# A change to a kernel

A Trainium2 kernel in Tile. Each change is traced through the code before it is run; then its result is given, and at the end why.

## The inputs

From the reference program:

~~~python
D_MODEL = 1024
BATCH = 1
SEQ = 512
DEPTH = 2
GROUP_WIDTH = D_MODEL // 4
MIX_WIDTH = 4 * GROUP_WIDTH
FOX_HEADS = 4
FOX_HEAD_DIM = GROUP_WIDTH // FOX_HEADS
Q_BLOCK = 128
GLA_HEADS = 4
GLA_DV = GROUP_WIDTH // GLA_HEADS
GLA_DK = GLA_DV // 2
GLA_GATE_RANK = 16
GLA_GATE_TAU = 16.0
GLA_CHUNK = 64
MLA_HEADS = 4
MLA_NOPE_DIM = 64
MLA_ROPE_DIM = 32
MLA_V_DIM = GROUP_WIDTH // MLA_HEADS
MLA_Q_LORA = 256
MLA_KV_LORA = 128
ROPE_THETA = 10000.0
SSM_D_INNER = GROUP_WIDTH
SSM_HEAD_DIM = 64
SSM_HEADS = SSM_D_INNER // SSM_HEAD_DIM
SSM_GROUPS = 2
SSM_STATE = 128
SSM_CONV = 4
SSM_CHUNK = 128
SSM_CONV_DIM = SSM_D_INNER + 2 * SSM_GROUPS * SSM_STATE
FFN_HIDDEN = -(-8 * D_MODEL // (3 * 256)) * 256
EPS = 1e-6
IN_COLS = sum(IN_SPLITS)
kernel_name = "hybrid_fox_gla_mla_ssd_block"
~~~

The reference program's inputs, by name, type and shape:

~~~text
x: float32 [1, 512, 1024]
positions: int32 [1, 512]
norm1: float32 [2, 1024]
w_in: float32 [2, 1024, 3000]
fox_f_bias: float32 [2, 4]
gla_gate_w2: float32 [2, 16, 128]
gla_gate_b: float32 [2, 128]
gla_out_norm: float32 [2, 64]
mla_q_norm: float32 [2, 256]
mla_w_uq: float32 [2, 256, 384]
mla_kv_norm: float32 [2, 128]
mla_w_ukv: float32 [2, 128, 512]
ssm_conv_w: float32 [2, 4, 768]
ssm_conv_b: float32 [2, 768]
ssm_dt_bias: float32 [2, 4]
ssm_A_log: float32 [2, 4]
ssm_D: float32 [2, 4]
ssm_norm: float32 [2, 256]
w_out: float32 [2, 1024, 1024]
norm2: float32 [2, 1024]
w_gate: float32 [2, 1024, 2816]
w_up: float32 [2, 1024, 2816]
w_down: float32 [2, 2816, 1024]
final_norm: float32 [1024]
~~~

## The kernel

This version passes the check below. Parts that the changes do not touch are left out, as marked.

~~~python
import numpy as np
import concourse.bass as bass
import concourse.tile as tile
from concourse import mybir
AF = mybir.ActivationFunctionType
ALU = mybir.AluOpType
F32 = mybir.dt.float32
F32R = mybir.dt.float32r
I32 = mybir.dt.int32
PSUM = bass.MemoryType.PSUM
P = 128
T = 512
NB = T // P
D = 1024
KC = D // P
HID = 2816
HC = HID // P
EPS = 1e-6
FQ, FK, FV, FF = 0, 256, 512, 768
GQ, GK, GV, GR, GG = 772, 900, 1028, 1284, 1540
MCQ, MCKV, MKR = 1556, 1812, 1940
SZ, SXBC, SDT = 1972, 2228, 2996
NEG = -1.0e30
TAU = 16.0
AHEAD = 2
RAWS, PARTS = 2, 3
LOOKAHEAD = 2
RATE_F, RATE_M, RATE_S, RATE_G = 2, 2, 1, 2
WARM = 12
FRONT_COLS = (GR, GR + 128, SZ, SZ + 128) + tuple(SXBC + 128 * j for j in range(6))
RINGS = dict(a=8, b=8, c=8, l=8, rg=2, m=2, gv=2, fv=2, as_=2, at=2, g=4, f=6)
ACT_SET = "natural_log_exp_and_others"
HID_PARTS = ((0, 8), (8, 15), (15, 22))
def _rope_inv():
    return np.float32(10000.0) ** (-(np.arange(16, dtype=np.float32) / np.float32(16.0)))
def _consts():
    c = np.zeros((P, 2), np.float32)
    d = np.arange(P) % 32
    c[:, 0] = _rope_inv()[d % 16]
    c[:, 1] = np.where(d < 16, -1.0, 1.0)
    return c
def _pieces():
    full = 6.283185307179586476925286766559
    rest, out = full, []
    for bits in (8, 8, 8, 24):
        m, e = np.frexp(rest)
        q = np.floor(m * 2.0 ** bits) / 2.0 ** bits * 2.0 ** e
        out.append(float(np.float32(q)))
        rest = rest - out[-1]
    return out
def trunk(tc, I, out, depth=2, dbg=None):
    nc = tc.nc
    PE, V, S, G = nc.tensor, nc.vector, nc.scalar, nc.gpsimd
    def blk(i, n=P):
        return slice(i * n, (i + 1) * n)
    from contextlib import ExitStack
    with ExitStack() as es:
        pool = lambda name, bufs=1, **k: es.enter_context(tc.tile_pool(name=name, bufs=bufs, **k))
        cp = pool("const")
        xp = pool("resid")
        ap = pool("act", bufs=8)
        wp = pool("weights", bufs=3)
        sp = pool("small", bufs=1)
        mp = pool("mix", bufs=1)
        pj = pool("psum_proj", bufs=2, space=PSUM)
        pm = pool("psum_mix", bufs=4, space=PSUM)
        pa = pool("psum_acc", bufs=2, space=PSUM)
        def ps_proj(name):
            return pj.tile([P, T], F32, tag="pj", name=name)
        def ps_mix(name):
            return pm.tile([P, T], F32, tag="pm", name=name)
        def ps_acc(name):
            return pa.tile([P, T], F32, tag="pa", name=name)
        def tmp(tag, name, cols=T, dt=F32, parts=P):
            return mp.tile([parts, cols], dt, tag=tag, bufs=RINGS[tag], name=name)
        xb = [[], []]
        def load_x(half):
            for b in range(NB):
                t = tmp("a", f"x_{b}_{half}")
                nc.sync.dma_start(t, I["x"][0, blk(b), blk(half, T)])
                xb[half].append(t)
        load_x(0)
        prn = tmp("f", "prn", P, parts=32)
        for src, r0 in (("norm1", 0), ("norm2", 16)):
            nc.scalar.dma_start(prn[r0:r0 + 16, :], I[src].rearrange("l (k p) -> (l k) p", p=P))
        pcn = cp.tile([P, 32], F32, name="pcn")
        pcv = cp.tile([P, 82], F32, name="pcv")
        col = lambda i: pcn[:, i:i + 1] if i < 32 else pcv[:, i - 32:i - 31]
        ones = cp.tile([P, P], F32, name="ones")
        V.memset(ones, 1.0)
        onec = ones[:, 0:1]
        ident = cp.tile([P, P], F32, name="ident")
        G.affine_select(ident, ones, pattern=[[-1, P]], compare_op=ALU.is_equal, fill=0.0, base=0,
                        channel_multiplier=1)
        pps = ps_mix("pps")
        for _ in range(WARM):
            PE.matmul(pps[:, P:2 * P], lhsT=ones, rhs=ones, start=True, stop=True)
        PE.transpose(pps[:, 0:32], prn, ident[0:32, 0:32])
        gains = V.tensor_copy(pcn, pps[:, 0:32])
        S.preload_act_table_set(ACT_SET)
        tri = cp.tile([P, P], F32, name="tri")
        G.affine_select(tri, ones, pattern=[[1, P]], compare_op=ALU.is_ge, fill=0.0, base=0,
                        channel_multiplier=-1)
        zeros = tmp("f", "zeros", P)
        V.memset(zeros, 0.0)
        maskT = cp.tile([P, P], F32, name="maskT")
        G.affine_select(maskT, zeros, pattern=[[1, P]], compare_op=ALU.is_ge, fill=NEG, base=0,
                        channel_multiplier=-1)
        maskA = cp.tile([P, T], F32, name="maskA")
        V.memset(maskA, 0.0)
        G.affine_select(maskA[:, 384:512], zeros, pattern=[[-1, P]], compare_op=ALU.is_ge, fill=-NEG, base=0,
                        channel_multiplier=1)
        ones_h = cp.tile([P, P], F32, name="ones_h")
        V.memset(ones_h, 0.0)
        V.memset(ones_h[0:64, 0:64], 1.0)
        V.memset(ones_h[64:128, 64:128], 1.0)
        gmask = cp.tile([P, 64], I32, name="gmask")
        for half in range(2):
            V.tensor_copy(gmask[blk(half, 64)], tri[blk(half, 64), blk(half, 64)])
        sel = cp.tile([40, 4, P], F32R, name="sel")
        for h in range(4):
            V.tensor_tensor(sel[:, h, :], ident[0:40, 4 + h:5 + h].broadcast_to((40, P)),
                            ident[0:40, 36 + h:37 + h].broadcast_to((40, P)), op=ALU.add)
        def load_vectors():
            prow = tmp("f", "prow", P)
            for r0, src in ((0, I["ssm_conv_w"].rearrange("l t (k p) -> (l t k) p", p=P)),
                            (48, I["ssm_conv_b"].rearrange("l (k p) -> (l k) p", p=P)),
                            (60, I["gla_gate_b"]),
                            (62, I["mla_q_norm"].rearrange("l (k p) -> (l k) p", p=P)),
                            (66, I["mla_kv_norm"]),
                            (68, I["ssm_norm"].rearrange("l (k p) -> (l k) p", p=P)),
                            (72, I["final_norm"].rearrange("(k p) -> k p", p=P))):
                n = src.shape[0]
                nc.scalar.dma_start(prow[r0:r0 + n, :], src)
            for half in range(2):
                nc.scalar.dma_start(prow[80:82, blk(half, 64)], I["gla_out_norm"])
            ps = ps_mix("ppv")
            PE.transpose(ps[:, 0:82], prow[0:82], ident[0:82, 0:82])
            V.tensor_copy(pcv, ps[:, 0:82])
        bc = cp.tile([P, 2, 16], F32, name="bc")
        for i, nm in enumerate(("fox_f_bias", "ssm_dt_bias", "ssm_A_log", "ssm_D")):
            nc.gpsimd.dma_start(bc[:, :, 4 * i:4 * i + 4], I[nm].unsqueeze(0).broadcast_to((P, 2, 4)))
        rc = cp.tile([P, 2], F32, name="rc")
        dcol = cp.tile([P, 2, 2], F32, name="dcol")
# ... lines 145 to 148 left out
        gsgn = cp.tile([P, 8], F32, name="gsgn")
        V.memset(gsgn[:, 0:4], -1.0)
        V.memset(gsgn[:, 4:8], 1.0)
        gbias = cp.tile([P, 2, 8], F32, name="gbias")
        gfac = cp.tile([P, 2, 8], F32, name="gfac")
# ... lines 154 to 157 left out
        cs = cp.tile([P, T], F32, name="cs")
        def rope_tables():
            ang, kk, ab = tmp("g", "ang"), tmp("g", "kk"), tmp("g", "ab")
            posi = tmp("g", "posi", T, I32)
            nc.gpsimd.dma_start(posi, I["positions"].broadcast_to((P, T)))
            nc.gpsimd.dma_start(rc, I["rope_const"])
            V.tensor_copy(ang, posi)
            V.tensor_scalar(ang, ang, rc[:, 0:1], None, op0=ALU.mult)
            V.tensor_scalar(kk, ang, float(1.0 / (2.0 * np.pi)), 12582912.0, op0=ALU.mult, op1=ALU.add)
            V.tensor_scalar(kk, kk, -12582912.0, None, op0=ALU.add)
            for c in _pieces():
                V.scalar_tensor_tensor(ang, kk, -c, ang, op0=ALU.mult, op1=ALU.add)
            pi = float(np.nextafter(np.float32(np.pi), np.float32(0)))
            V.tensor_scalar(ang, ang, pi, -pi, op0=ALU.min, op1=ALU.max)
            V.scalar_tensor_tensor(ab, ang, -1.0, ang, op0=ALU.mult, op1=ALU.max)
            V.tensor_scalar(ab, ab, -1.0, float(np.pi / 2), op0=ALU.mult, op1=ALU.add)
            S.activation(cs[64:96], ab[64:96], AF.Sin)
            S.activation(cs[96:128], ang[96:128], AF.Sin)
            V.tensor_scalar(cs[96:128], cs[96:128], rc[96:128, 1:2], None, op0=ALU.mult)
            V.memset(cs[0:64], 1.0)
        class Weights:
            def __init__(self):
                self.queue, self.ready, self.n = [], [], 0
            def add(self, load, nk, ncol, pack=None):
                self.queue.append((load, nk, ncol, pack))
            def fetch(self):
                load, nk, ncol, pack = self.queue.pop(0)
                i, n = self.n, nk * ncol
                self.n += 1
                raw = wp.tile([P, 1024], F32, tag="wr", bufs=RAWS, name=f"wr{i}")
                load(raw[:, :n].rearrange("p (k c) -> p k c", k=nk), raw)
                h, lo = (wp.tile([P, 1024], F32R, tag=f"w{c}", bufs=PARTS, name=f"w{c}{i}") for c in "hl")
                if pack is None:
                    S.copy(h[:, :n], raw[:, :n])
                    V.tensor_tensor(lo[:, :n], raw[:, :n], h.bitcast(F32)[:, :n], op=ALU.subtract)
                else:
                    for dst, src in pack:
                        S.copy(dst(h), src(raw))
                        V.tensor_tensor(dst(lo), src(raw), dst(h.bitcast(F32)), op=ALU.subtract)
                    nk, ncol = pack_shape[nk, ncol]
                    n = nk * ncol
                self.ready.append(tuple(t[:, :n].rearrange("p (k c) -> p k c", k=nk) for t in (h, lo)))
            def prefetch(self, n):
                while self.queue and len(self.ready) < n:
                    self.fetch()
            def get(self):
                self.prefetch(AHEAD + 1)
                return self.ready.pop(0)
        W = Weights()
        pack_shape = {(2, 384): (2, 512), (1, 512): (1, 512)}
        def add_block(*srcs):
            nk = sum(s.shape[0] for s in srcs) // P
            def load(v, raw):
                k = 0
                for s in srcs:
                    n = s.shape[0] // P
                    nc.sync.dma_start(v[:, k:k + n, :], s.rearrange("(k p) c -> p k c", p=P))
                    k += n
            W.add(load, nk, srcs[0].shape[1])
        def add_small(l):
            def load(v, raw):
                G.memset(raw, 0.0)
                w = I["w_in"][l].rearrange("(k p) c -> p k c", p=P)
                for dst, src, n in ((0, FF, 4), (4, SDT, 4), (32, GG, 16), (64, MKR, 32), (96, MKR + 16, 16),
                                    (112, MKR, 16)):
                    nc.sync.dma_start(v[:, :, dst:dst + n], w[:, :, src:src + n])
            W.add(load, KC, P)
        def add_mla(l):
            v8 = lambda t, n: t[:, :8 * n].rearrange("p (k c) -> p k c", k=8)
            cut = lambda a, n, w: (lambda t: v8(t, w)[:, :, a:a + n])
            W.add(lambda v, raw: nc.sync.dma_start(v, I["mla_w_uq"][l].rearrange("(k p) c -> p k c", p=P)), 2, 384,
                  [(cut(d0, n, 128), cut(s0, n, 96)) for d0, s0, n in ((0, 0, 96), (96, 80, 16), (112, 64, 16))])
            dst = lambda i: (lambda t: t[:, blk(i, 256)].rearrange("p (h c) -> p h c", h=4))
            src = lambda i: (lambda t: t[:, :512].rearrange("p (h c) -> p h c", h=4)[:, :, blk(i, 64)])
            W.add(lambda v, raw: nc.sync.dma_start(raw[:, :512], I["mla_w_ukv"][l]), 1, 512,
                  [(dst(i), src(i)) for i in range(2)])
        def layer_weights(l):
# ... lines 235 to 252 left out
            for j0, j1 in HID_PARTS:
                for j in range(j0, j1):
                    add_block(I["w_gate"][l][:, blk(j)])
                    add_block(I["w_up"][l][:, blk(j)])
                for m in range(KC):
                    add_block(I["w_down"][l, j0 * P:j1 * P, blk(m)])
        for l in range(depth):
            layer_weights(l)
        def prod(ps, w, act, c0=0, ks=None, t=slice(0, T)):
            wh, wl = w
            n = len(act) if ks is None else KC
            for k in range(n) if ks is None else ks:
                ah, al = (a[:, t] for a in act[k])
                PE.matmul(ps, lhsT=wh[:, k, c0:c0 + P], rhs=ah, start=k == 0, stop=False)
                PE.matmul(ps, lhsT=wl[:, k, c0:c0 + P], rhs=ah, start=False, stop=False)
                last = PE.matmul(ps, lhsT=wh[:, k, c0:c0 + P], rhs=al, start=False, stop=k == n - 1)
            return last
        def prod_tok(ps, parts, b):
            n = len(parts)
            for k, ((ah, al), wh, wl) in enumerate(parts):
                PE.matmul(ps, lhsT=ah[:, blk(b)], rhs=wh, start=k == 0, stop=False)
                PE.matmul(ps, lhsT=ah[:, blk(b)], rhs=wl, start=False, stop=False)
                PE.matmul(ps, lhsT=al[:, blk(b)], rhs=wh, start=False, stop=k == n - 1)
        def rsqrt(ps, n, tag, name, r=None):
            v, t = tmp(tag, f"{name}v"), tmp(tag, f"{name}t")
            r = tmp(tag, f"{name}r") if r is None else r
            V.tensor_scalar(v, ps, 1.0 / n, EPS, op0=ALU.mult, op1=ALU.add)
            S.activation(t, v, AF.Ln)
            S.activation(r, t, AF.Exp, scale=-0.5)
            S.activation(t, r, AF.Square)
            V.scalar_tensor_tensor(v, t, -0.5, v, op0=ALU.mult, op1=ALU.mult)
            V.scalar_tensor_tensor(r, v, 1.5, r, op0=ALU.add, op1=ALU.mult)
            return r
        def rsqrt_col(src, name, n=NB):
            v, t = (sp.tile([P, n], F32, tag=f"rc{i}", name=f"{name}{i}") for i in "vt")
            r = sp.tile([P, n], F32, tag="rcr", bufs=2, name=f"{name}c")
            V.tensor_scalar(v, src, 1.0 / D, EPS, op0=ALU.mult, op1=ALU.add)
            S.activation(t, v, AF.Ln)
            S.activation(r, t, AF.Exp, scale=-0.5)
            V.tensor_tensor(t, r, r, op=ALU.mult)
            V.scalar_tensor_tensor(v, t, -0.5, v, op0=ALU.mult, op1=ALU.mult)
            V.scalar_tensor_tensor(r, v, 1.5, r, op0=ALU.add, op1=ALU.mult)
            return r
        class Norm:
            def __init__(self, g0, name):
                self.g0, self.name, self.act = g0, name, []
            def chunk(self, k, src=None):
                name, g = self.name, col(self.g0 + k)
                src = xT[k] if src is None else src
                ah = ap.tile([P, T], F32R, tag="ah", name=f"{name}h{k}")
                al = ap.tile([P, T], F32R, tag="al", name=f"{name}l{k}")
                S.activation(ah, src, AF.Copy, scale=g)
                V.scalar_tensor_tensor(al, src, g, ah.bitcast(F32), op0=ALU.mult, op1=ALU.subtract)
                self.act.append((ah, al))
            def square(self, k):
                if k == 0:
                    self.acc = tmp("g", f"{self.name}acc")
                    S.activation(self.acc, xT[k], AF.Square)
                else:
                    sq = tmp("f", f"{self.name}q{k}")
                    S.activation(sq, xT[k], AF.Square)
                    (V if k == KC - 1 else G).tensor_tensor(self.acc, self.acc, sq, op=ALU.add)
            def columns(self):
                self.ps = ps_mix(f"{self.name}ms")
                for b in range(NB):
                    PE.matmul(self.ps[:, b:b + 1], lhsT=self.acc[:, blk(b)], rhs=onec, start=True, stop=True)
                self.col = rsqrt_col(self.ps[:, 0:4], self.name)
            def spread(self):
                dg = tmp("f", f"{self.name}dg")
                V.tensor_tensor(dg.rearrange("p (b t) -> p b t", b=NB), ident.unsqueeze(1).broadcast_to((P, NB, P)),
                                self.col.unsqueeze(2).broadcast_to((P, NB, P)), op=ALU.mult)
                ps = ps_mix(f"{self.name}sp")
                PE.matmul(ps, lhsT=ones, rhs=dg, start=True, stop=True)
                r = sp.tile([P, T], F32, tag="rn", name=f"{self.name}r")
                S.copy(r, ps)
                return r
            def first_two(self, pa_, pb_, split=KC - 1):
                wa, wb = W.get(), W.get()
                for ks in (range(split), range(split, KC)):
                    for ps, w in ((pa_, wa), (pb_, wb)):
                        last = prod(ps, w, self.act, ks=ks)
                with tc.issue_after(last.ins):
                    self.columns()
                return self.spread()
        def mix_tile(name):
            return tmp("m", f"{name}mix")
        def mix_operand(src, name):
            h = ap.tile([P, T], F32R, tag="ah", name=f"{name}mh")
            lo = ap.tile([P, T], F32R, tag="al", name=f"{name}ml")
            S.copy(h, src)
            V.tensor_tensor(lo, src, h.bitcast(F32), op=ALU.subtract)
            return h, lo
        def joint_gates(l, sm, res):
            ps = ps_mix(f"jg{l}")
            for b in range(NB):
                PE.transpose(ps[:, 8 * b:8 * b + 8], sm[0:8, blk(b)], ident[0:8, 0:8])
            j = lambda nm: sp.tile([P, 4, 8], F32, tag=f"j{nm}", name=f"j{nm}{l}")
            f2 = lambda t: t.rearrange("p b c -> p (b c)")
# ... lines 351 to 372 left out
            pre = sp.tile([P, 3, 4], F32, tag="jpre", name=f"jpre{l}")
# ... lines 374 to 378 left out
            pr = ps_mix(f"jr{l}")
            for b in range(NB):
                PE.transpose(pr[0:8, blk(b)], csum[:, b, :], ident)
            rows = sm[0:8]
            S.copy(rows, pr[0:8, :])
            rr = sp.tile([40, T], F32R, tag="jrr", name=f"jrr{l}")
# ... lines 385 to 387 left out
            ncs = sp.tile([P, 4, 4], F32, tag="jn", name=f"jn{l}")
            V.tensor_scalar(ncs, csum[:, :, 4:8], -1.0, None, op0=ALU.mult)
            dec = sp.tile([P, 4, 4], F32, tag="jd", name=f"jd{l}")
            V.tensor_tensor(dec, ncs, tot[:, :, 4:8], op=ALU.add)
            res.update(rr=rr, spl=spl, ncs=ncs, dec=dec, tot=tot)
        def ssm(l, fr, g_, res):
# ... lines 394 to 397 left out
            etot = sp.tile([P, 4, 4], F32, tag="jet", name=f"jet{l}")
# ... lines 399 to 401 left out
            for b0 in (0, 2):
                ps = ps_mix(f"xt{l}_{b0}")
                for b in (b0, b0 + 1):
                    for c in range(2):
                        PE.transpose(ps[:, blk(2 * (b - b0) + c)], xs[c][:, blk(b)], ident)
                v4 = lambda t: t.rearrange("p (b h d) -> p b h d", b=2, h=4)
                bc4 = lambda t: t.unsqueeze(3).broadcast_to((P, 2, 4, 64))
# ... lines 409 to 411 left out
            for g in range(2):
                ps = ps_mix(f"bt{l}_{g}")
                for b in range(3):
                    PE.transpose(ps[:, blk(b)], Bm[g][:, blk(b)], ident)
                S.copy(bt[g][:, 0:384], ps[:, 0:384])
            yield
            sv = [st[0][:, 0:256], st[0][:, 256:512], st[1][:, 0:256]]
            for b in range(3):
# ... lines 420 to 423 left out
                if b == 0:
                    V.tensor_copy(sv[0], ps[:, 0:256])
                else:
                    for h in range(4):
                        V.scalar_tensor_tensor(sv[b][:, blk(h, 64)], sv[b - 1][:, blk(h, 64)], etot[:, b, h:h + 1],
                                               ps[:, blk(h, 64)], op0=ALU.mult, op1=ALU.add)
            yield
            for g in range(2):
                sc = ps_mix(f"sc{l}_{g}")
                for b in range(NB):
                    PE.matmul(sc[:, blk(b)], lhsT=Bm[g][:, blk(b)], rhs=Cm[g][:, blk(b)], start=True, stop=True)
                y = ps_acc(f"y{l}_{g}")
                scs = tmp("g", f"scs{l}_{g}")
                S.copy(scs, sc)
                for hh in range(2):
# ... lines 439 to 446 left out
                    V.tensor_tensor(w, pb.rearrange("p (b l) -> p b l", b=4),
                                    maskT.unsqueeze(1).broadcast_to((P, 4, P)), op=ALU.add)
                    for b in range(NB):
                        S.activation(w[:, b, :], w[:, b, :], AF.Exp, bias=ncs[:, b, h:h + 1])
                    V.tensor_tensor(wf, wf, scs, op=ALU.mult)
                    yield
                    ys = y[blk(hh, 64), :]
                    for b in range(NB):
                        PE.matmul(ys[:, blk(b)], lhsT=xdt[b // 2][:, blk(4 * (b % 2) + h, 64)], rhs=w[:, b, :],
                                  start=True, stop=not b)
# ... lines 457 to 461 left out
                G.tensor_tensor(t, t, z[g], op=ALU.mult)
                q = tmp("g", f"sq{l}_{g}")
                S.activation(q, t, AF.Square)
                yield
                pn = ps_mix(f"sn{l}_{g}")
                PE.matmul(pn, lhsT=ones, rhs=q, start=True, stop=True)
                rn = rsqrt(pn, P, "g", f"sn{l}_{g}")
                V.scalar_tensor_tensor(t, t, col(100 + 2 * l + g), rn, op0=ALU.mult, op1=ALU.mult)
                res.append(t)
        def gla_gate(l, sm, res):
            w2 = sp.tile([48, P], F32, tag="w2", name=f"w2{l}")
            nc.gpsimd.dma_start(w2[32:48], I["gla_gate_w2"][l])
            pg = ps_mix(f"gg{l}")
            PE.matmul(pg, lhsT=w2[32:48], rhs=sm[32:48, :], start=True, stop=True)
            b2 = col(92 + l)
            mn, e = tmp("g", f"gmn{l}"), tmp("g", f"ge{l}")
            V.tensor_scalar(mn, pg, b2, 0.0, op0=ALU.add, op1=ALU.min)
# ... lines 479 to 487 left out
            V.tensor_tensor_scan(Gc, restart, mn, 0.0, op0=ALU.mult, op1=ALU.add)
            res.append(Gc)
        def gla(l, q, k, v, rg, Gc, res):
            c8 = lambda t: t.rearrange("p (c t) -> p c t", c=8)
# ... lines 492 to 499 left out
            eg = sp.tile([P, 8], F32, tag="geg", name=f"geg{l}")
# ... lines 501 to 503 left out
            pk = ps_mix(f"gk{l}")
            for b in range(NB):
                PE.transpose(pk[:, blk(b)], ek[:, blk(b)], ident)
            kt = tmp("at", f"gkt{l}")
            S.copy(kt, pk)
            d, e32 = tmp("g", f"gd{l}"), tmp("g", f"ge32{l}")
# ... lines 510 to 517 left out
            def roles(h):
                qs, ks = (tmp("a", f"{nm}{l}_{h}", parts=96) for nm in ("gqs", "gks"))
                a = 32 * h
                first = lambda t, a: c8(t[a:a + 32])[:, :, 0:32]
                second = lambda t, a: c8(t[a:a + 32])[:, :, 32:64]
                for t, src, ed, half in ((qs, q, eqd, second), (ks, k, ekd, first)):
                    G.memset(t, 0.0)
                    V.tensor_tensor(half(t, 0), half(src, a), half(e32, a), op=ALU.mult)
                    V.tensor_tensor(first(t, 32), first(src, a), first(ed, a), op=ALU.mult)
                    V.tensor_tensor(second(t, 64), second(src, a), second(ed, a), op=ALU.mult)
                return qs, ks
            st = [None]
            for c in range(7):
# ... lines 531 to 535 left out
                s = mp.tile([P, 64], F32, tag=f"gst{c}", name=f"gst{l}_{c}")
                if c:
                    V.scalar_tensor_tensor(s, st[-1], eg[:, c:c + 1], ps[:, 0:64], op0=ALU.mult, op1=ALU.add)
                else:
                    V.tensor_copy(s, ps[:, 0:64])
                st.append(s)
                if c % 2:
                    yield
            for pr in range(2):
                o = ps_acc(f"go{l}_{pr}")
                for hh in range(2):
                    h = 2 * pr + hh
                    qs, ks = roles(h)
                    pt = ps_mix(f"ga{l}_{h}")
                    for c in range(8):
                        hp = 64 * (c % 2)
                        PE.matmul(pt[hp:hp + 64, blk(c // 2, 64)], lhsT=ks[:, blk(c, 64)], rhs=qs[:, blk(c, 64)],
                                  start=True, stop=True)
                    at = tmp("at", f"gat{l}_{h}")
                    G.memset(at, 0.0)
                    at = at.rearrange("p (b i) -> p b i", b=4)
                    for hf in range(2):
                        sl = blk(hf, 64)
                        V.copy_predicated(at[sl, :, sl], gmask[sl].unsqueeze(1).broadcast_to((64, 4, 64)),
                                          pt[sl, 0:256].rearrange("p (c i) -> p c i", c=4))
                    yield
                    for b in range(NB):
                        PE.matmul(o[blk(hh, 64), blk(b)], lhsT=v[b // 2][:, blk(4 * (b % 2) + h, 64)], rhs=at[:, b, :],
                                  start=True, stop=False, skip_group_check=True)
                        for c in (2 * b, 2 * b + 1):
                            if c:
                                PE.matmul(o[blk(hh, 64), blk(c, 64)], lhsT=st[c][blk(h, 32), :],
                                          rhs=eq[blk(h, 32), blk(c, 64)], start=False, stop=True, skip_group_check=True)
                sq = tmp("c", f"gsq{l}_{pr}")
                S.activation(sq, o, AF.Square)
                yield
                pn = ps_mix(f"gn{l}_{pr}")
                PE.matmul(pn, lhsT=ones_h, rhs=sq, start=True, stop=True)
                rn = rsqrt(pn, 64, "c", f"gn{l}_{pr}")
                V.scalar_tensor_tensor(sq, o, col(112 + l), rn, op0=ALU.mult, op1=ALU.mult)
                G.tensor_tensor(rg[pr], sq, rg[pr], op=ALU.mult)
                res.append(rg[pr])
        def attention(l, nm, terms, v, res):
            def front(h, qb):
                n, u = (qb + 1) * P, f"{nm}{l}_{h}_{qb}"
                ps = ps_mix(f"s{u}")
                for i, (q, k, d) in enumerate(terms[h]):
                    PE.matmul(ps[:, :n], lhsT=q[:d, blk(qb)], rhs=k[:d, :n], start=i == 0, stop=i == len(terms[h]) - 1)
                s = tmp("as_", f"as{u}")
                mx = sp.tile([P, 2], F32, tag="amx", bufs=8, name=f"mx{u}")
                V.tensor_tensor_reduce(s[:, :n], ps[:, :n], maskA[:, T - n:], 1.0, 3.0e38, ALU.add, ALU.min,
                                       accum_out=mx[:, 0:1])
                S.activation(s[:, :n], s[:, :n], AF.Exp, scale=-1.0, bias=mx[:, 0:1], accum_out=mx[:, 1:2])
                V.reciprocal(mx[:, 1:2], mx[:, 1:2])
                V.tensor_scalar(s[:, :n], s[:, :n], mx[:, 1:2], None, op0=ALU.mult)
                return s
            def back(h, qb, s, o):
                n, u = (qb + 1) * P, f"{nm}{l}_{h}_{qb}"
                pt = ps_mix(f"pt{u}")
                for kb in range(qb + 1):
                    PE.transpose(pt[:, blk(kb)], s[:, blk(kb)], ident)
                t = tmp("at", f"at{u}")
                S.copy(t[:, :n], pt[:, :n])
                for kb in range(qb + 1):
                    PE.matmul(o[blk(h % 2, 64), blk(qb)], lhsT=v[kb // 2][:, blk(4 * (kb % 2) + h, 64)],
                              rhs=t[:, blk(kb)], start=kb == 0, stop=kb == qb)
            blocks = [(h, qb) for h in range(4) for qb in range(NB)]
            o, held = None, []
            for i in range(len(blocks) + LOOKAHEAD):
                if i < len(blocks):
                    while len(terms) <= blocks[i][0]:
                        yield
                    held.append(front(*blocks[i]))
                if i >= LOOKAHEAD:
                    h, qb = blocks[i - LOOKAHEAD]
                    if (h % 2, qb) == (0, 0):
                        o = ps_acc(f"{nm}o{l}_{h // 2}")
                    back(h, qb, held.pop(0), o)
                    if (h % 2, qb) == (1, NB - 1):
                        res.append(mix_operand(o, f"{nm}{l}_{h // 2}"))
                yield
        def latents(l, nm, chunks, g0, res):
            sqs = []
            for i, c in enumerate(chunks):
                sq = tmp("f", f"msq{nm}{l}_{i}")
                S.activation(sq, c, AF.Square)
                sqs.append(sq)
            if len(sqs) == 2:
                G.tensor_tensor(sqs[0], sqs[0], sqs[1], op=ALU.add)
            yield
            ps = ps_mix(f"mn{nm}{l}")
            PE.matmul(ps, lhsT=ones, rhs=sqs[0], start=True, stop=True)
            rn = rsqrt(ps, P * len(chunks), "f", f"mr{nm}{l}")
            yield
            for i, c in enumerate(chunks):
                V.scalar_tensor_tensor(c, c, col(g0 + i), rn, op0=ALU.mult, op1=ALU.mult)
                h = tmp("l", f"m{nm}h{l}_{i}", dt=F32R)
                lo = tmp("l", f"m{nm}l{l}_{i}", dt=F32R)
                S.copy(h, c)
                V.tensor_tensor(lo, c, h.bitcast(F32), op=ALU.subtract)
                res.append((h, lo))
        def last_part(us):
            acc, xg, banks = tmp("g", "nfacc"), [], {}
            def feature(m, ps, t):
                V.tensor_tensor(xT[m][:, t], xT[m][:, t], ps[:, t], op=ALU.add)
                V.tensor_scalar(xg[m][:, t], xT[m][:, t], col(104 + m), None, op0=ALU.mult)
                sq = tmp("f", f"nfq{m}") if m else acc
                S.activation(sq[:, t], xT[m][:, t], AF.Square)
                if m:
                    (G if m < KC - 2 else V).tensor_tensor(acc[:, t], acc[:, t], sq[:, t], op=ALU.add)
            def turn(b, m, bank=None):
                if (b, m // 4) not in banks:
                    banks[b, m // 4] = bank(f"fo{b}_{m // 4}")
                PE.transpose(banks[b, m // 4][:, blk(m % 4)], xg[m][:, blk(b)], ident)
            pair = []
            for m in range(KC):
                xg.append(ap.tile([P, T], F32, tag="ah", name=f"xg{m}"))
                ps, w = ps_proj(f"dl_{m}"), W.get()
                if m >= KC - 2:
                    pair.append((m, ps, w))
                    continue
                prod(ps, w, us)
                feature(m, ps, slice(0, T))
                for b in range(2):
                    turn(b, m, ps_acc if m >= 4 else ps_mix)
            for half in range(2):
                t, bs = blk(half, 256), range(2 * half, 2 * half + 2)
                for m, ps, w in pair:
                    prod(ps[:, t], w, us, t=t)
                    feature(m, ps, t)
                for m in range(KC) if half else (6, 7):
                    for b in bs:
                        turn(b, m, ps_proj if m >= 4 else ps_mix)
                ps = ps_mix(f"fms{half}")
                for b in bs:
                    PE.matmul(ps[:, b % 2:b % 2 + 1], lhsT=acc[:, blk(b)], rhs=onec, start=True, stop=True)
                rc = rsqrt_col(ps[:, 0:2], f"nf{half}", 2)
                for h in range(2):
                    for b in bs:
                        o = tmp("c", f"foo{b}_{h}")
                        if b % 2:
                            V.tensor_scalar(o, banks[b, h], rc[:, b % 2:b % 2 + 1], None, op0=ALU.mult)
                        else:
                            S.activation(o, banks[b, h], AF.Copy, scale=rc[:, b % 2:b % 2 + 1])
                        nc.sync.dma_start(out[0, blk(b), blk(h, T)], o)
        class Runner:
            def __init__(self):
                self.act = []
            def start(self, gen, rate=1):
                self.act.append((gen, rate))
            def step(self):
                for item in list(self.act):
                    for _ in range(item[1]):
                        if next(item[0], self) is self:
                            self.act.remove(item)
                            break
            def drain(self, *gens):
                while any(g in [a[0] for a in self.act] for g in gens):
                    self.step()
        R = Runner()
        xT = [xp.tile([P, T], F32, name=f"xT{k}") for k in range(KC)]
        with tc.issue_after(gains.ins):
            W.prefetch(1)
            load_x(1)
            W.prefetch(2)
        norm = Norm(0, "n1_0")
        ssq = cp.tile([P, 2, NB], F32, name="ssq")
        for half in range(2):
            for b in range(NB):
                S.activation(tmp("f", f"xq{half}_{b}"), xb[half][b], AF.Square, accum_out=ssq[:, half, b:b + 1])
        ps2 = [ps_mix(f"ft0_{j}") for j in range(2)]
        w2 = [W.ready.pop(0) for _ in range(2)]
        for k in range(KC):
            ps = (ps_acc if k % 2 else ps_proj)(f"xt_{k}")
            for b in range(NB):
                PE.transpose(ps[:, blk(b)], xb[k // 4][b][:, blk(k % 4)], ident)
            norm.chunk(k, ps)
            last = V.tensor_copy(xT[k], ps)
            for j in range(2):
                prod(ps2[j], w2[j], norm.act, ks=[k])
        with tc.issue_after(last.ins):
            load_vectors()
            W.prefetch(2)
            rope_tables()
        V.tensor_tensor(ssq[:, 0], ssq[:, 0], ssq[:, 1], op=ALU.add)
        norm.col = rsqrt_col(ssq[:, 0], "n1_0")
        r = norm.spread()
        for l in range(depth):
            act = norm.act
            if l:
                ps2 = [ps_mix(f"ft{l}_{j}") for j in range(2)]
                r = norm.first_two(*ps2)
            rcol = norm.col
            ps = ps_proj(f"sm{l}")
            prod(ps, W.get(), act)
            sm = sp.tile([P, T], F32, tag="sm", name=f"sm{l}")
            V.tensor_tensor(sm, ps, r, op=ALU.mult)
            gates = {}
            R.start(joint_gates(l, sm, gates))
            rg, fr = [], []
            for j in range(10):
                if j < 2:
                    ps = ps2[j]
                else:
                    ps = ps_proj(f"ft{l}_{j}")
                    prod(ps, W.get(), act)
                a = tmp("f", f"fa{l}_{j}")
                if j < 4:
                    V.tensor_tensor(a, ps, r, op=ALU.mult)
                else:
                    c = tmp("f", f"cv{l}_{j}")
                    V.tensor_tensor(c, ps, r, op=ALU.mult)
                    wc = lambda t: col(32 + l * 24 + t * 6 + j - 4)
                    S.activation(a, c, AF.Identity, scale=wc(3), bias=col(80 + l * 6 + j - 4))
                    for n in (1, 2, 3):
                        V.scalar_tensor_tensor(a[:, n:], c[:, :T - n], wc(3 - n), a[:, n:], op0=ALU.mult, op1=ALU.add)
                o = tmp("rg" if j < 2 else "a", f"fo{l}_{j}")
                silu = S.activation(o, a, AF.Silu)
                (rg if j < 2 else fr).append(o)
                R.step()
            with tc.issue_after(silu.ins):
                S.preload_act_table_set(ACT_SET)
            mix_a = {"s": [], "g": []}
            Gl = []
            def behind(gen):
                for i in range(99):
                    with tc.issue_after(silu.ins):
                        if next(gen, gen) is gen:
                            return
                    yield
            g_s = behind(ssm(l, fr, gates, mix_a["s"]))
            R.start(g_s, RATE_S)
            R.step()
            def plain(tag, name, scale=1.0):
                ps = ps_proj(f"{name}{l}")
                prod(ps, W.get(), act)
                t = tmp(tag, f"{name}t{l}")
                V.scalar_tensor_tensor(t, ps, scale, r, op0=ALU.mult, op1=ALU.mult)
                R.step()
                return t
            def tokens(tag):
                v = [tmp(tag, f"{tag}{l}_{i}") for i in range(2)]
                ws = [W.get(), W.get()]
                parts = [(act[k], ws[k // 4][0][:, k % 4, :], ws[k // 4][1][:, k % 4, :]) for k in range(KC)]
                for b in range(NB):
                    ps = ps_proj(f"{tag}p{l}_{b}")[:, 0:256]
                    prod_tok(ps, parts, b)
                    S.activation(v[b // 2][:, blk(b % 2, 256)], ps, AF.Copy, scale=rcol[:, b:b + 1])
                    if b % 2:
                        R.step()
                return v
# ... lines 787 to 789 left out
            for c in range(2):
                hold = {}
                for nm, scale, one, row in (("k", 1.0, -1.0, 66), ("q", -0.125, 1.0, 64)):
                    ps = ps_proj(f"f{nm}p{l}_{c}")
                    prod(ps, W.get(), act)
                    for hh in range(2):
                        h, sl = 2 * c + hh, blk(hh, 64)
# ... lines 797 to 799 left out
                        S.copy(a[0:64], t)
                        lo, again = (b[0:64], a[64:128]) if nm == "k" else (a[64:128], b[0:64])
                        V.tensor_tensor(lo, t, a.bitcast(F32)[0:64], op=ALU.subtract)
                        S.copy(again, t)
# ... lines 804 to 807 left out
                for hh in range(2):
                    f_terms.append([(hold["q", hh][i], hold["k", hh][i], n) for i, n in ((0, P), (1, 68))])
                if c == 0:
                    fv = tokens("fv")
                    g_f = attention(l, "f", f_terms, fv, mix_f)
                    R.start(g_f, RATE_F)
            lat = {"k": [], "q": []}
# ... lines 815 to 817 left out
            cq = [plain("f", f"mcq{c}") for c in range(2)]
            g_lat.append(latents(l, "q", cq, 94 + 2 * l, lat["q"]))
            R.start(g_lat[1])
            R.start(gla_gate(l, sm, Gl))
            gq = plain("a", "gq", 32.0 ** -0.5)
            gk = plain("a", "gk")
            gv = tokens("gv")
            g_g = gla(l, gq, gk, gv, rg, Gl[0], mix_a["g"])
            R.start(g_g, RATE_G)
            R.drain(*g_lat)
            wq = W.get()
            mqh = []
            for hd in range(4):
                ps = ps_proj(f"uq{l}_{hd}")
                prod(ps, wq, lat["q"], c0=hd * P)
                t = tmp("b", f"mqh{l}_{hd}")
                V.scalar_tensor_tensor(t, ps, -(96.0 ** -0.5), cs, op0=ALU.mult, op1=ALU.mult)
                mqh.append(t)
                if hd % 2:
                    R.step()
            wk = W.get()
            mkh = [tmp("b", f"mkh{l}_{hd}") for hd in range(4)]
            for c in range(2):
                ps = ps_proj(f"uk{l}_{c}")
                prod(ps, wk, lat["k"], c0=c * P)
                S.copy(mkh[2 * c][0:64], ps[0:64])
                last = V.tensor_copy(mkh[2 * c + 1][0:64], ps[64:128])
# ... lines 845 to 847 left out
            S.copy(x2[64:96], x[96:128])
            with tc.issue_after(last.ins):
                V.tensor_tensor(mkh[0][64:96], x[64:96], x2[64:96], op=ALU.add)
            V.tensor_copy(mkh[0][96:128], mkh[0][64:96])
# ... lines 852 to 866 left out
            for i in range(4):
                w = W.get()
                for c in range(2):
                    m = 2 * i + c
                    ps = ps_proj(f"oa{l}_{m}")
                    prod(ps, w, ops, c0=c * P)
                    V.tensor_tensor(xT[m], xT[m], ps, op=ALU.add)
                    R.step()
            R.drain(g_g)
            mix_g = [mix_operand(t, f"mg{l}_{i}") for i, t in enumerate(mix_a["g"])]
            for nm, ops in (("g", mix_g), ("m", mix_m)):
                if nm == "m":
                    R.drain(g_m)
                for i in range(2):
                    w = W.get()
                    for c in range(4):
                        m = 4 * i + c
                        ps = (ps_mix if nm == "m" else ps_proj)(f"o{nm}{l}_{m}")
                        prod(ps, w, ops, c0=c * P)
                        V.tensor_tensor(xT[m], xT[m], ps, op=ALU.add)
                        R.step()
                        if nm == "m":
                            norm2.chunk(m)
                            norm2.square(m)
            act = norm2.act
            last_layer = l == depth - 1
            norm = None if last_layer else Norm((l + 1) * 8, f"n1_{l + 1}")
            r = None
            for j0, j1 in HID_PARTS:
                us = []
                for j in range(j0, j1):
                    pg, pu = ps_proj(f"g{l}_{j}"), ps_mix(f"u{l}_{j}")
                    if r is None:
                        r = norm2.first_two(pg, pu)
                    else:
                        prod(pg, W.get(), act)
                    t, s = tmp("f", f"ft{l}_{j}"), tmp("f", f"fs{l}_{j}")
                    V.tensor_tensor(t, pg, r, op=ALU.mult)
                    silu = S.activation(s, t, AF.Silu)
                    G.tensor_tensor(s, s, r, op=ALU.mult)
                    if j:
                        prod(pu, W.get(), act)
                    V.tensor_tensor(t, pu, s, op=ALU.mult)
                    uh, ul = tmp("a", f"uh{l}_{j}", dt=F32R), tmp("b", f"ul{l}_{j}", dt=F32R)
                    S.copy(uh, t)
                    V.tensor_tensor(ul, t, uh.bitcast(F32), op=ALU.subtract)
                    us.append((uh, ul))
                if j1 == HC:
                    with tc.issue_after(silu.ins):
                        S.preload_act_table_set(ACT_SET)
                if j1 == HC and last_layer:
                    last_part(us)
                    continue
                for m in range(KC):
                    ps = ps_proj(f"d{l}_{j0}_{m}")
                    prod(ps, W.get(), us)
                    V.tensor_tensor(xT[m], xT[m], ps, op=ALU.add)
                    if j1 == HC:
                        norm.chunk(m)
                        norm.square(m)
_INS = ["x", "positions", "norm1", "w_in", "fox_f_bias", "gla_gate_w2", "gla_gate_b", "gla_out_norm",
        "mla_q_norm", "mla_w_uq", "mla_kv_norm", "mla_w_ukv", "ssm_conv_w", "ssm_conv_b", "ssm_dt_bias",
        "ssm_A_log", "ssm_D", "ssm_norm", "w_out", "norm2", "w_gate", "w_up", "w_down", "final_norm"]
def kernel(**inputs):
# ... lines 931 to 935 left out
    I = {}
    for n in _INS + ["rope_const"]:
        a = arrays[f"in_{n}_dram"]
        I[n] = nc.dram_tensor(f"in_{n}_dram", a.shape, mybir.dt.from_np(a.dtype), kind="ExternalInput").ap()
    out = nc.dram_tensor("out_0_dram", (1, T, D), F32, kind="ExternalOutput").ap()
    with tile.TileContext(nc) as tc:
        trunk(tc, I, out)
    r = run_bass_kernel_spmd(nc, [arrays], core_ids=[0])
    return r.results[0]["out_0_dram"]
~~~

## The check

Each version is built for the chip and then run in the instruction-level simulator with its race detector on. The run must end, and the outputs must be finite and agree with the reference within bounds. A version can fail by a data race, a semaphore race, a deadlock, NaN or inf, wrong values, a read of memory that it has not written, or a refusal by the build. The simulator fills memory that was never written with NaN and refuses most reads of bytes that still belong to an earlier tile. Tile gives a tile its slot at its first write; tiles of one tag take their slots in the order in which the code first writes them, while other ready work may be reordered; a deadlock over slots is found when the kernel is built.

## Change 1, to the kernel above

~~~diff
--- before.py
+++ after.py
@@ -22,13 +22,13 @@
 SZ, SXBC, SDT = 1972, 2228, 2996
 NEG = -1.0e30
 TAU = 16.0
-AHEAD = 2
-RAWS, PARTS = 2, 3
-LOOKAHEAD = 2
+AHEAD = 1
+RAWS, PARTS = 4, 2
+LOOKAHEAD = 1
 RATE_F, RATE_M, RATE_S, RATE_G = 2, 2, 1, 2
 WARM = 12
 FRONT_COLS = (GR, GR + 128, SZ, SZ + 128) + tuple(SXBC + 128 * j for j in range(6))
-RINGS = dict(a=8, b=8, c=8, l=8, rg=2, m=2, gv=2, fv=2, as_=2, at=2, g=4, f=6)
+RINGS = dict(a=8, b=8, c=8, l=8, rg=2, m=2, gv=2, fv=2, as_=3, at=2, g=5, f=4)
 ACT_SET = "natural_log_exp_and_others"
 HID_PARTS = ((0, 8), (8, 15), (15, 22))
 def _rope_inv():
~~~

### Trace

1. Hunk lines.
   - `AHEAD` 2→1: `get` keeps 2 weight blocks ready before its pop, down from 3.
   - `RAWS` 2→4, `PARTS` 3→2: tag `wr` has 4 slots, and tags `wh` and `wl` have 2 each, all `[P, 1024]` fp32-sized (4 KiB per partition).
   - `LOOKAHEAD` 2→1: attention runs `front` one block ahead of `back`.
   - `RINGS`: `as_` 2→3, `g` 4→5, `f` 6→4, all slots of 2 KiB.

2. Space. `wr` adds 2×4 = 8 KiB, and `wh` and `wl` together drop 2×4 = 8 KiB. `as_` adds 2 KiB, `g` adds 2 KiB, and `f` drops 2×2 = 4 KiB. The sum is 0 bytes per partition, so there is no allocation refusal. PSUM pools are unchanged: 2+4+2 = 8 banks.

3. Weights with two parts. Can two blocks held at once starve? At the start `W.prefetch(1)` and `W.prefetch(2)` fetch blocks 0 and 1, and both are popped into `w2`. The later `W.prefetch(2)` fetches blocks 2 and 3, whose `S.copy(h...)` waits for blocks 0 and 1. Those are released by the eight trips of `prod(ps2[j], w2[j], norm.act, ks=[k])`, which need only `norm.chunk` results and nothing from blocks 2 or 3.
   In `first_two` and `tokens` two `get` calls run. The first has 2 ready and pops one; the second fetches a third and pops one. The third block waits for the first one's slot, whose matmuls read only the two blocks already loaded. In `last_part` the last two blocks are both held in `pair` while the queue empties. `wq` is held alone through four `prod` calls, with one block ready behind it. No cycle appears here. `raw` with 4 slots only loosens waits.

4. Attention. With lookahead 1, trip 0 calls `front` on block 0; trip 1 calls `front` on block 1 and `back` on block 0; the loop's 17 trips end with `back` on block 15. `held` contains at most 2 entries at a time and `as_` has 3 slots. The accumulator is requested when `(h % 2, qb) == (0, 0)` before `back`, so `o` is set. `mx` has 8 slots. Indices agree.

5. Tag `f`, ordinary users. A front trip with j ≥ 4 writes `a` and `c`, two tiles, `c` freed at the last `V.scalar_tensor_tensor` and `a` at the silu. An FFN trip writes `t` and `s`, also two. `spread` uses one `dg`. At the start `prn`, `zeros` and `prow` are each freed by readers, and each `xq`, which nothing reads, by its own write; none of these waits on later `f` tiles. Four slots suffice for these.

6. Tag `f`, query latents: how many tiles must live together? `cq = [plain("f", f"mcq{c}") for c in range(2)]` writes two `f` tiles. They are chunks of `latents(l, "q", cq, 94 + 2 * l, lat["q"])` and stay needed until
   `V.scalar_tensor_tensor(c, c, col(g0 + i), rn, op0=ALU.mult, op1=ALU.mult)`
   and the copy and subtraction after it. Call their slots 0 and 1.
   `sq = tmp("f", f"msq{nm}{l}_{i}")` takes two more, slots 2 and 3, once other users have left. The add frees the second and the `ones` matmul into `ps` frees the first.

7. Next is `rn = rsqrt(ps, P * len(chunks), "f", f"mr{nm}{l}")`, with no `r` passed, so `v`, `t` and `r` all come from `f`. `V.tensor_scalar(v, ps, ...)` can take slot 2 and `S.activation(t, v, AF.Ln)` slot 3. Then `S.activation(r, t, AF.Exp, scale=-0.5)` is the first write of `r` and needs a fifth slot.
   - `v` is still read by `V.scalar_tensor_tensor(v, t, -0.5, v, ...)`, after `r`.
   - `t` is rewritten by `S.activation(t, r, AF.Square)`, after `r`.
   - both `cq` tiles are read with `rn`, after `r`.

   All four holders wait on `r`, and `r` waits for one of their slots. With 6 slots five fitted; with 4 they cannot. Does any order escape? Each release needs every accessor of its tile, and every one of these tiles has an accessor that depends on `r`. No reordering helps.

8. Remaining places. The key latents' chunk tags are in lines left out; those could only add holders. The gate and gla lines left out are not needed for this cycle. `g` with 5 slots is looser than before.

9. Weighing. The only fault found is the slot cycle on `f` in the query latents of layer 0: five simultaneously live tiles in four slots, certain on every schedule and met while the kernel is being built. Weights, attention and space close. The forecast is a deadlock over slots.

Verdict before the run: it deadlocks (chance of passing: 3 in 100).

### Result

The version deadlocked.

~~~text
DeadlockException: Deadlock detected!
Tile mrk0t_1570 (needed by I-1573, InstActivation from kernel.py::280) is waiting for a slot of tag 'f' of pool 'mix' (bufs=4); all of that tag's slots are held by mckvt0_1347, mcq0t0_1433, mcq1t0_1514, mrk0v_1569.
Tile gqs0_3_2249 (needed by I-2251, InstMemset from kernel.py::524) is waiting for a slot of tag 'a' of pool 'mix' (bufs=8); all of that tag's slots are held by gks0_0_2076, gks0_1_2137, gks0_2_2216, gkt0_1697, gqs0_0_2075, gqs0_1_2136, gqs0_2_2215, gqt0_1609.
Tile wh26_2033 (needed by I-2035, InstTensorCopy from kernel.py::191) is waiting for a slot of tag 'wh' of pool 'weights' (bufs=2); all of that tag's slots are held by wh24_1759, wh25_1932.
Tile wr30_2569 (needed by I-2570, InstDMACopy from kernel.py::214) is waiting for a slot of tag 'wr' of pool 'weights' (bufs=4); all of that tag's slots are held by wr26_2030, wr27_2180, wr28_2366, wr29_2465.
If the tiles on a line above must be live at the same time, raise bufs= for their tag or give some of them another tag.
  line 941, in kernel: with tile.TileContext(nc) as tc:
~~~

## Trying a fix

Step 7 found the cycle on `f`; the message meets it in the key latents instead: mckvt0_1347, mcq0t0_1433, mcq1t0_1514 and mrk0v_1569 fill bufs=4, mrk0t_1570 waits, and `r` follows, so six slots are needed. `f=6` supplies them; `RAWS` at 3 pays the 4 KiB.

~~~diff
--- before.py
+++ after.py
@@ -24,10 +24,10 @@
 TAU = 16.0
 AHEAD = 1
-RAWS, PARTS = 4, 2
+RAWS, PARTS = 3, 2
 LOOKAHEAD = 1
 RATE_F, RATE_M, RATE_S, RATE_G = 2, 2, 1, 2
 WARM = 12
 FRONT_COLS = (GR, GR + 128, SZ, SZ + 128) + tuple(SXBC + 128 * j for j in range(6))
-RINGS = dict(a=8, b=8, c=8, l=8, rg=2, m=2, gv=2, fv=2, as_=3, at=2, g=5, f=4)
+RINGS = dict(a=8, b=8, c=8, l=8, rg=2, m=2, gv=2, fv=2, as_=3, at=2, g=5, f=6)
 ACT_SET = "natural_log_exp_and_others"
 HID_PARTS = ((0, 8), (8, 15), (15, 22))
~~~

Six `f` slots hold the three chunks and `v`, `t` and `r` together, as in the passing kernel. Space stays at that kernel's total: `wr` adds 4 KiB, the parts drop 8, `as_` and `g` add 2 each. The waits on `a`, `wh` and `wr` look like consequences of the first. The remaining risk is a second cycle through two-slot parts or the shifted attention order; the printed lines show none. Chance of passing: 90 in 100.

The patched version passed the check.

The pass confirms that `f=6` with `RAWS` at 3 lets the build order everything and the outputs agree; the patched version was not run on a chip. For the check it cures the fault, adding no order. It gives up the cut of `f` and one of the two added `wr` slots; `as_=3`, `g=5`, `PARTS` 2 and both shorter lookaheads stay. Whether 4 KiB more would have fitted with `RAWS` at 4 was not tested.

## Why change 1 failed

The deciding rule is the message's own: tiles of one tag that must be live together need as many `bufs`. The query chunks are written by `plain("f", f"mcq{c}")` before the key's `rsqrt` has its slots, and they wait for the query's own `rn`, whose tiles come later in the tag's order. The lines that write the key's chunk and start its generator are not printed; that the chunk is in `f`, and that the key's `v` comes after both query chunks, is read from the tile names and numbers in the message. The passing kernel was protected by `f=6`, which is exactly the demand, with no slot to spare.

On a chip. The build stops while the instructions are being ordered, so no program exists and nothing reaches a chip.

The trace in hindsight. The trace had the right tag and the right helper, but the wrong call and tile, so the cause was only partly reached. Step 7 decided it: its "`r` waits for one of their slots" describes the query's `r`, while the build stopped at the key's `t`, one tile earlier in the helper and one call earlier. Step 6 gave the query's squares slots 2 and 3 "once other users have left", but the key's chunk and `v` held those slots and could not leave. Step 9's "the query latents of layer 0: five simultaneously live tiles" should be the key latents with six.

Step 8 passed the key latents by because their chunk tags are left out, though `latents` and the `plain("f", f"mcq{c}")` line are printed; its guess that they could only add holders proved right. By the count of step 7 the query call would also jam at four slots, but the build stopped before that was shown.

To carry over. When a tag's slot count is cut, count the live tiles across generators that interleave, including inputs already written for a later generator that are waiting their turn, and not only those of one helper call.
